# Start phase of the step kernel: layer-0 shift and scale computed as four tensor-engine products from one weight layout, with a new load order and a new split of the modulation work

A Trainium2 kernel in Tile, reviewed for correctness before it was run.

## The reference

~~~python
import jax, jax.numpy as jnp
from jax import lax
import numpy as np
D_MODEL = 1024
BATCH = 1
SEQ = 128
DEPTH = 2
DEC_BATCH = 1
DEC_SEQ = 512
PAST_LEN = 128
GRID_W = 64
NA_HEADS = 8
NA_HEAD_DIM = 64
NA_WIDTH = NA_HEADS * NA_HEAD_DIM
NA_ROWS = 8
NA_COLS = 16
NA_SCALE = NA_HEAD_DIM ** -0.5
MLA_HEADS = 8
MLA_NOPE = 64
MLA_ROPE = 32
MLA_V = 64
MLA_WIDTH = MLA_HEADS * MLA_V
Q_LORA = 256
KV_LORA = 128
MLA_SCALE = (MLA_NOPE + MLA_ROPE) ** -0.5
ROPE_THETA = 10000.0
Q_BLOCK = 128
FN_GROUPS = 4
FN_GROUP_W = 128
FN_WIDTH = FN_GROUPS * FN_GROUP_W
EPS = 1e-6
SPLIT_SIZES = (3 * NA_WIDTH, NA_WIDTH, Q_LORA, KV_LORA, MLA_ROPE, MLA_WIDTH, FN_WIDTH, FN_WIDTH, 3 * D_MODEL)
SPLIT_POINTS = tuple(sum(SPLIT_SIZES[:i + 1]) for i in range(len(SPLIT_SIZES) - 1))
D_IN = sum(SPLIT_SIZES)
kernel_name = 'hybrid_flow_natten_mla_fnet_step'
def rms_norm(x, g):
    xf = x.astype(jnp.float32)
    y = xf * lax.rsqrt(jnp.mean(xf * xf, axis=-1, keepdims=True) + EPS)
    return (y * g.astype(jnp.float32)).astype(x.dtype)
def axial_rope_tables(n, dtype):
    t = jnp.arange(n, dtype=jnp.int32)
    row = (t // GRID_W).astype(jnp.float32)
    col = (t % GRID_W).astype(jnp.float32)
    half = MLA_ROPE // 2
    inv_freq = ROPE_THETA ** (-jnp.arange(0, half, 2, dtype=jnp.float32) / half)
    ar = row[:, None] * inv_freq[None, :]
    ac = col[:, None] * inv_freq[None, :]
    ang = jnp.concatenate([ar, ar, ac, ac], axis=-1)
    return jnp.cos(ang).astype(dtype), jnp.sin(ang).astype(dtype)
def _rotate_half(z):
    z1, z2 = jnp.split(z, 2, axis=-1)
    return jnp.concatenate([-z2, z1], axis=-1)
def apply_axial_rope(x, cos, sin):
    xr, xc = jnp.split(x, 2, axis=-1)
    rot = jnp.concatenate([_rotate_half(xr), _rotate_half(xc)], axis=-1)
    return x * cos + rot * sin
def branch_inputs(x, cond, w_ada, b_ada, norm_g, w_in):
    shift, scale, gate = jnp.split(jax.nn.silu(cond) @ w_ada + b_ada, 3, axis=-1)
    xm = rms_norm(x, norm_g) * (1.0 + scale) + shift
    parts = jnp.split(xm @ w_in, SPLIT_POINTS, axis=-1)
    return gate, parts
def merge_branches(o_na, o_mla, o_fn, gate_na, gate_mla, gate_fn, merge_logits,
                   w_o_na, w_o_mla, w_o_fourier, w_out):
    g_na, g_mla, g_fn = jnp.split(jax.nn.sigmoid(merge_logits), 3, axis=-1)
    merged = (g_na * ((o_na * jax.nn.silu(gate_na)) @ w_o_na)
              + g_mla * ((o_mla * jax.nn.silu(gate_mla)) @ w_o_mla)
              + g_fn * ((o_fn * jax.nn.silu(gate_fn)) @ w_o_fourier))
    return merged @ w_out
def dense_attend(q, k, v):
    s = jnp.einsum('bqhd,bkhd->bhqk', q, k).astype(jnp.float32) * NA_SCALE
    p = jax.nn.softmax(s, axis=-1).astype(v.dtype)
    return jnp.einsum('bhqk,bkhd->bqhd', p, v)
def neighbourhood_attend(q, k, v, k_ctx, v_ctx, bias_table):
    B, N = q.shape[0], q.shape[1]
    rows = N // GRID_W
    kr = min(NA_ROWS, rows)
    r = np.arange(rows)
    row_start = np.clip(r - kr // 2, 0, rows - kr)
    row_idx = row_start[:, None] + np.arange(kr)[None, :]
    dr = row_idx - r[:, None]
    col = np.arange(GRID_W)
    col_start = np.clip(col - NA_COLS // 2, 0, GRID_W - NA_COLS)
    dc = col[None, :] - col[:, None]
    col_in = (col[None, :] >= col_start[:, None]) & (col[None, :] < col_start[:, None] + NA_COLS)
    bias = bias_table[:, (dr + NA_ROWS - 1)[:, None, :, None],
                      np.clip(dc + NA_COLS - 1, 0, 2 * NA_COLS - 2)[None, :, None, :]]
    qg = q.reshape(B, rows, GRID_W, NA_HEADS, NA_HEAD_DIM)
    kg = k.reshape(B, rows, GRID_W, NA_HEADS, NA_HEAD_DIM)[:, row_idx]
    vg = v.reshape(B, rows, GRID_W, NA_HEADS, NA_HEAD_DIM)[:, row_idx]
    s_loc = jnp.einsum('brchd,brijhd->bhrcij', qg, kg).astype(jnp.float32) * NA_SCALE + bias.astype(jnp.float32)[None]
    s_loc = jnp.where(col_in[:, None, :], s_loc, -jnp.inf)
    s_loc = s_loc.reshape(B, NA_HEADS, rows, GRID_W, kr * GRID_W)
    s_ctx = jnp.einsum('brchd,blhd->bhrcl', qg, k_ctx).astype(jnp.float32) * NA_SCALE
    p = jax.nn.softmax(jnp.concatenate([s_loc, s_ctx], axis=-1), axis=-1).astype(v.dtype)
    n_loc = kr * GRID_W
    o = (jnp.einsum('bhrck,brkhd->brchd', p[..., :n_loc], vg.reshape(B, rows, n_loc, NA_HEADS, NA_HEAD_DIM))
         + jnp.einsum('bhrcl,blhd->brchd', p[..., n_loc:], v_ctx))
    return o.reshape(B, N, NA_WIDTH)
def mla_queries(q_lat, q_norm_g, w_uq):
    q = rms_norm(q_lat, q_norm_g) @ w_uq
    q = q.reshape(q.shape[0], q.shape[1], MLA_HEADS, MLA_NOPE + MLA_ROPE)
    return q[..., :MLA_NOPE], q[..., MLA_NOPE:]
def mla_keys_values(ckv, w_ukv):
    kv = (ckv @ w_ukv).reshape(ckv.shape[0], ckv.shape[1], MLA_HEADS, MLA_NOPE + MLA_V)
    return kv[..., :MLA_NOPE], kv[..., MLA_NOPE:]
def mla_attend(q_nope, q_rope, k_nope, k_rope, v):
    s = (jnp.einsum('bqhd,bkhd->bhqk', q_nope, k_nope)
         + jnp.einsum('bqhr,bkr->bhqk', q_rope, k_rope))
    p = jax.nn.softmax(s.astype(jnp.float32) * MLA_SCALE, axis=-1).astype(v.dtype)
    return jnp.einsum('bhqk,bkhd->bqhd', p, v)
def mla_blockwise_attend(q_nope, q_rope, k_nope, k_rope, v):
    B, N = q_nope.shape[0], q_nope.shape[1]
    nb = N // Q_BLOCK
    qn = q_nope.reshape(B, nb, Q_BLOCK, MLA_HEADS, MLA_NOPE).transpose(1, 0, 2, 3, 4)
    qr = q_rope.reshape(B, nb, Q_BLOCK, MLA_HEADS, MLA_ROPE).transpose(1, 0, 2, 3, 4)
    o = lax.map(lambda a: mla_attend(a[0], a[1], k_nope, k_rope, v), (qn, qr))
    return o.transpose(1, 0, 2, 3, 4).reshape(B, N, MLA_WIDTH)
def fourier_mix(u):
    B, N = u.shape[0], u.shape[1]
    ug = u.astype(jnp.float32).reshape(B, N, FN_GROUPS, FN_GROUP_W)
    y = jnp.fft.fft2(ug, axes=(1, 3), norm='ortho').real
    return y.reshape(B, N, FN_WIDTH).astype(u.dtype)
def context_layer(x, c_ctx, w_ada, b_ada, norm_g, w_in, q_norm_g, kv_norm_g, w_uq, w_ukv,
                  w_o_na, w_o_mla, w_o_fourier, w_out):
    B, N = x.shape[0], x.shape[1]
    gate, parts = branch_inputs(x, c_ctx, w_ada, b_ada, norm_g, w_in)
    qkv, gate_na, q_lat, ckv_raw, k_rope, gate_mla, u_fn, gate_fn, merge_logits = parts
    q, k, v = [t.reshape(B, N, NA_HEADS, NA_HEAD_DIM) for t in jnp.split(qkv, 3, axis=-1)]
    o_na = dense_attend(q, k, v).reshape(B, N, NA_WIDTH)
    ckv = rms_norm(ckv_raw, kv_norm_g)
    q_nope, q_rope = mla_queries(q_lat, q_norm_g, w_uq)
    k_nope, v_mla = mla_keys_values(ckv, w_ukv)
    o_mla = mla_attend(q_nope, q_rope, k_nope, k_rope, v_mla).reshape(B, N, MLA_WIDTH)
    o_fn = fourier_mix(u_fn)
    out = merge_branches(o_na, o_mla, o_fn, gate_na, gate_mla, gate_fn, merge_logits,
                         w_o_na, w_o_mla, w_o_fourier, w_out)
    return x + gate * out, k, v, ckv, k_rope
def latent_layer(x, c, na_k_ctx, na_v_ctx, ckv_ctx, krope_ctx, cos, sin,
                 w_ada, b_ada, norm_g, w_in, q_norm_g, kv_norm_g, w_uq, w_ukv, na_bias,
                 w_o_na, w_o_mla, w_o_fourier, w_out):
    B, N = x.shape[0], x.shape[1]
    gate, parts = branch_inputs(x, c[:, None, :], w_ada, b_ada, norm_g, w_in)
    qkv, gate_na, q_lat, ckv_raw, k_rope, gate_mla, u_fn, gate_fn, merge_logits = parts
    q, k, v = [t.reshape(B, N, NA_HEADS, NA_HEAD_DIM) for t in jnp.split(qkv, 3, axis=-1)]
    o_na = neighbourhood_attend(q, k, v, na_k_ctx, na_v_ctx, na_bias)
    ckv = rms_norm(ckv_raw, kv_norm_g)
    q_nope, q_rope = mla_queries(q_lat, q_norm_g, w_uq)
    q_rope = apply_axial_rope(q_rope, cos[:, None, :], sin[:, None, :])
    k_rope = apply_axial_rope(k_rope, cos, sin)
    k_nope_lat, v_lat = mla_keys_values(ckv, w_ukv)
    k_nope_ctx, v_ctx = mla_keys_values(ckv_ctx, w_ukv)
    k_nope_all = jnp.concatenate([k_nope_lat, k_nope_ctx], axis=1)
    k_rope_all = jnp.concatenate([k_rope, krope_ctx], axis=1)
    v_all = jnp.concatenate([v_lat, v_ctx], axis=1)
    o_mla = mla_blockwise_attend(q_nope, q_rope, k_nope_all, k_rope_all, v_all)
    o_fn = fourier_mix(u_fn)
    out = merge_branches(o_na, o_mla, o_fn, gate_na, gate_mla, gate_fn, merge_logits,
                         w_o_na, w_o_mla, w_o_fourier, w_out)
    return x + gate * out
def setup_inputs(seed: int = 0) -> dict:
    key = jax.random.key(seed)
    ks = jax.random.split(key, 24)
    def nrm(k, shape, scale):
        return jax.random.normal(k, shape, jnp.float32) * scale
    return {
        'x_prompt': nrm(ks[0], (BATCH, SEQ, D_MODEL), 1.0),
        'x_sample': nrm(ks[1], (DEC_BATCH, DEC_SEQ, D_MODEL), 1.0),
        'cache_na_k': nrm(ks[2], (DEC_BATCH, DEPTH, PAST_LEN, NA_HEADS, NA_HEAD_DIM), 1.0),
        'cache_na_v': nrm(ks[3], (DEC_BATCH, DEPTH, PAST_LEN, NA_HEADS, NA_HEAD_DIM), 1.0),
        'cache_mla_ckv': nrm(ks[4], (DEC_BATCH, DEPTH, PAST_LEN, KV_LORA), 1.0),
        'cache_mla_krope': nrm(ks[5], (DEC_BATCH, DEPTH, PAST_LEN, MLA_ROPE), 1.0),
        'c': nrm(ks[6], (DEC_BATCH, D_MODEL), 1.0),
        'c_ctx': nrm(ks[7], (D_MODEL,), 1.0),
        'w_ada': nrm(ks[8], (DEPTH, D_MODEL, 3 * D_MODEL), 0.2 * D_MODEL ** -0.5),
        'b_ada': nrm(ks[9], (DEPTH, 3 * D_MODEL), 0.01),
        'norm_g': 1.0 + nrm(ks[10], (DEPTH, D_MODEL), 0.05),
        'w_in': nrm(ks[11], (DEPTH, D_MODEL, D_IN), D_MODEL ** -0.5),
        'q_norm_g': 1.0 + nrm(ks[12], (DEPTH, Q_LORA), 0.05),
        'kv_norm_g': 1.0 + nrm(ks[13], (DEPTH, KV_LORA), 0.05),
        'w_uq': nrm(ks[14], (DEPTH, Q_LORA, MLA_HEADS * (MLA_NOPE + MLA_ROPE)), Q_LORA ** -0.5),
        'w_ukv': nrm(ks[15], (DEPTH, KV_LORA, MLA_HEADS * (MLA_NOPE + MLA_V)), KV_LORA ** -0.5),
        'na_bias': nrm(ks[16], (DEPTH, NA_HEADS, 2 * NA_ROWS - 1, 2 * NA_COLS - 1), 0.1),
        'w_o_na': nrm(ks[17], (DEPTH, NA_WIDTH, D_MODEL), NA_WIDTH ** -0.5),
        'w_o_mla': nrm(ks[18], (DEPTH, MLA_WIDTH, D_MODEL), MLA_WIDTH ** -0.5),
        'w_o_fourier': nrm(ks[19], (DEPTH, FN_WIDTH, D_MODEL), FN_WIDTH ** -0.5),
        'w_out': nrm(ks[20], (DEPTH, D_MODEL, D_MODEL), D_MODEL ** -0.5),
        'final_norm_g': 1.0 + nrm(ks[21], (D_MODEL,), 0.05),
    }
def reference(x_prompt, x_sample, cache_na_k, cache_na_v, cache_mla_ckv, cache_mla_krope, c, c_ctx,
              w_ada, b_ada, norm_g, w_in, q_norm_g, kv_norm_g, w_uq, w_ukv, na_bias,
              w_o_na, w_o_mla, w_o_fourier, w_out, final_norm_g):
    h_ctx = x_prompt
    h_lat = x_sample
    cos, sin = axial_rope_tables(x_sample.shape[1], x_sample.dtype)
    ks_na, vs_na, ckvs, krs = [], [], [], []
    for l in range(DEPTH):
        h_ctx, k_l, v_l, ckv_l, kr_l = context_layer(
            h_ctx, c_ctx, w_ada[l], b_ada[l], norm_g[l], w_in[l], q_norm_g[l], kv_norm_g[l],
            w_uq[l], w_ukv[l], w_o_na[l], w_o_mla[l], w_o_fourier[l], w_out[l])
        ks_na.append(k_l)
        vs_na.append(v_l)
        ckvs.append(ckv_l)
        krs.append(kr_l)
        h_lat = latent_layer(
            h_lat, c, cache_na_k[:, l], cache_na_v[:, l], cache_mla_ckv[:, l], cache_mla_krope[:, l],
            cos, sin, w_ada[l], b_ada[l], norm_g[l], w_in[l], q_norm_g[l], kv_norm_g[l],
            w_uq[l], w_ukv[l], na_bias[l], w_o_na[l], w_o_mla[l], w_o_fourier[l], w_out[l])
    y_prompt = rms_norm(h_ctx, final_norm_g)
    y_sample = rms_norm(h_lat, final_norm_g)
    new_na_k = jnp.stack(ks_na, axis=1)
    new_na_v = jnp.stack(vs_na, axis=1)
    new_mla_ckv = jnp.stack(ckvs, axis=1)
    new_mla_krope = jnp.stack(krs, axis=1)
    return (y_prompt, y_sample, new_na_k, new_na_v, new_mla_ckv, new_mla_krope)
_drawn_inputs = setup_inputs
def setup_inputs(seed=0):
    import zlib
    import numpy as np
    out = dict(_drawn_inputs(seed))
    spreads = {}
    factors = {'cache_na_k': 8.0,
     'cache_na_v': 8.0,
     'cache_mla_ckv': 8.0,
     'cache_mla_krope': 8.0,
     'b_ada': 3.914,
     'q_norm_g': 8.0,
     'w_uq': 8.0,
     'w_ukv': 5.632,
     'na_bias': 64.0,
     'w_o_na': 5.67,
     'w_o_mla': 5.684}
    for name, (base, spread) in spreads.items():
        noise = np.random.default_rng([zlib.crc32(name.encode()), seed]).standard_normal(out[name].shape)
        drawn = base * np.exp(spread * noise) if base else spread * noise
        out[name] = __import__('jax').numpy.asarray(drawn.astype(out[name].dtype))
    for name, factor in factors.items():
        out[name] = (out[name] * factor).astype(out[name].dtype)
    return out
~~~

## The kernel before

This version passed the check below.

Parts that the change does not touch are left out, as marked.

~~~python
from contextlib import ExitStack
import numpy as np
import concourse.bass as bass
import concourse.tile as tile
from concourse import mybir
from concourse._compat import with_exitstack
from concourse.masks import make_identity
F32 = mybir.dt.float32
F32R = mybir.dt.float32r
AF = mybir.ActivationFunctionType
ALU = mybir.AluOpType
AX = mybir.AxisListType
L = 2
D = 1024
KD = D // 128
NL, NC, NP = 512, 128, 128
T = NL + NC
H2 = T // 2
HEADS, HD = 8, 64
QL, KVL, ROPE = 256, 128, 32
GW = 64
ROWS = 8
EPS = 1e-6
NLAT = 3
NS = 1
NF = (5, 4, 0, 0)
LOP = range(5)
KU = ("ql1",)
ML = (1, 1, 0)
ME = (0, 2, 0)
MO = (0, 0, 0, 0, 2)
AE = (0, 0, 0, 1)
AO = (0, 0, 0, 0)
NP4 = 1
ORD = "ASBSUPCUDSSSSUSS"
MB1, MB2 = 0, 6
MLA_SCALE = (HD + ROPE) ** -0.5
NA_SCALE = HD ** -0.5
NH = 264
UC = 272
WU = 4 * UC
HALVES = ((0, H2), (H2, T))
C_Q, C_K, C_V, C_GNA = 0, 512, 1024, 1536
C_QL, C_CKV, C_KR, C_GMLA = 2048, 2304, 2432, 2464
C_U, C_GFN, C_LOG = 2976, 3488, 4000
GROUP_KEYS = ((0, 1), (0, 1, 2), (1, 2, 3), (2, 3))
GROUP_COL = (0, 0, 256, 384)
GROUP_N = (384, 512, 512, 384)
GROUP_BIAS = (256, 640, 768, 0)
GROUP_TILES = (("p", 0, 1), ("p", 0, 1, 2), (1, 2, 3, "p"), (2, 3, "p"))
def unit_list():
    u = ["ckv", "ql0", "ql1"]
    for c in range(2):
        u += [f"gfn{2 * c}", f"gfn{2 * c + 1}"]
    u += [f"mp{p}" for p in range(4)]
    for b in range(3):
        u += [f"lg{b}{m}" for m in range(KD)]
        u += [f"op{b}{i}" for i in range(KD // 2)]
    u += [f"gmla{p}" for p in range(4)]
    u += [f"v{c}{k}" for c in range(2) for k in range(2)]
    u += [f"q{p}" for p in range(4)] + [f"k{p}" for p in range(4)] + [f"gna{p}" for p in range(4)]
    u += [f"wo{m}" for m in range(KD)]
    return {n: i for i, n in enumerate(u)}
UNITS = unit_list()
@with_exitstack
def step_kernel(ctx: ExitStack, tc: tile.TileContext, io):
    nc = tc.nc
    act, dve, pool, pe, sp = nc.scalar, nc.vector, nc.gpsimd, nc.tensor, nc.sync
    sb = ctx.enter_context(tc.tile_pool(name="sb", bufs=1))
    ps = ctx.enter_context(tc.tile_pool(name="ps", bufs=1, space=bass.MemoryType.PSUM))
    dr = ctx.enter_context(tc.tile_pool(name="dr", bufs=1, space=bass.MemoryType.DRAM))
    BUFS = dict(xh=8, xl=8, wr=3, wh=3, wl=3, a=2, q=4, k=6, m=7, v=8, p=9, pt=6, t=4, l=2, lt=3, sc=1, ob=2, gt=1, fh=1, st=14)
    SIZE = dict(xh=T, xl=T, wr=WU, wh=WU, wl=WU, q=T, k=896, m=T, v=512, p=T, pt=512, t=T, l=T, lt=T, ob=T, gt=T, fh=512, sc=1024, st=8, a=512)
    count = [0]
    def tl(tag, shape, dt=F32):
        count[0] += 1
        return sb.tile(shape, dt, name=f"{tag}{count[0]}", tag=tag, bufs=BUFS[tag])
    def sb_t(tag, dt=F32, n=None):
        return tl(tag, [128, n or SIZE[tag]], dt)
    def psum(tag):
        count[0] += 1
        if tag == "s":
            return ps.tile([128, 2, 512], F32, name=f"s{count[0]}", tag="s", bufs=1)
        return ps.tile([128, 512], F32, name=f"{tag}{count[0]}", tag=tag, bufs={"g": 3, "pt": 2, "o": 1}[tag])
    ident = sb.tile([128, 128], F32, name="ident")
    make_identity(nc, ident)
    onesr = sb.tile([128, 128], F32R, name="onesr")
    ones = onesr.bitcast(F32)
    pool.memset(ones, 1.0)
    vecs = sb.tile([128, L, 12], F32, name="vecs")
    fing = sb.tile([128, KD], F32, name="fing")
    bada = sb.tile([128, L, 24], F32, name="bada")
    rtk = sb.tile([128, 2, 128], F32, name="rtk")
    gate_d = dr.tile([3, KD, 128, T], F32, name="gate_d")
    br_d = dr.tile([3, 4, 128, T], F32, name="br_d")
    h_d = dr.tile([KD, 128, T], F32, name="h_d")
    def unit(l, name, n=1024):
        src = io["wu"][l, int(name[1:])] if name[0] == "u" else io["wt"][l, UNITS[name], :, :n]
        r = sb_t("wr")
        sp.dma_start(out=r[:, :n], in_=src)
        wh, wl = sb_t("wh", F32R), sb_t("wl", F32R)
        act.activation(out=wh[:, :n], in_=r[:, :n], func=AF.Copy)
        pool.tensor_tensor(out=wl[:, :n], in0=r[:, :n], in1=wh[:, :n].bitcast(F32), op=ALU.subtract)
        return wh, wl
    def load(shape_n, src, tag="l"):
        t = sb_t(tag)
        d = t[:, :shape_n]
        if chain:
            with tc.issue_after(chain[0]):
                i = sp.dma_start(out=d, in_=src)
        else:
            i = sp.dma_start(out=d, in_=src)
        chain[:] = [i.ins]
        return t
    chain = []
    def split(hi, lo, src, e="dve"):
        act.activation(out=hi, in_=src, func=AF.Copy)
        (pool if e == "pool" else dve).tensor_tensor(out=lo, in0=src, in1=hi.bitcast(F32), op=ALU.subtract)
    def mm3(out, pairs):
        n = len(pairs)
        for i, (ah, al, bh, bl) in enumerate(pairs):
            pe.matmul(out, ah, bh, start=i == 0, stop=False)
            pe.matmul(out, ah, bl, start=False, stop=False)
            pe.matmul(out, al, bh, start=False, stop=i == n - 1)
    def gemm_t(w, xs, nk, evac, off=0, spans=HALVES):
        wh, wl = w
        for i, (a, b) in enumerate(spans):
# ... lines 128 to 132 left out
    def rsqrt(sums, inv, w, y, view=lambda z: z):
# ... lines 134 to 136 left out
        dve.scalar_tensor_tensor(out=y, in0=w, scalar=1.5, in1=y, op0=ALU.add, op1=ALU.mult)
    def rms(tiles, inv, y, spans, banks=None):
        eps = EPS / inv / 128
        for (a, b) in spans:
            n = b - a
            acc = None
            for i, h in enumerate(tiles):
                s = sb_t("t")
                act.activation(out=s[:, :n], in_=h[:, a:b], func=AF.Square)
                if acc is None:
                    acc = s
                elif n <= 512 and i == len(tiles) - 1:
                    last = s
                elif i == 1:
                    dve.scalar_tensor_tensor(out=acc[:, :n], in0=acc[:, :n], scalar=eps, in1=s[:, :n], op0=ALU.add, op1=ALU.add)
                else:
                    dve.tensor_tensor(out=acc[:, :n], in0=acc[:, :n], in1=s[:, :n], op=ALU.add)
            if len(tiles) == 1:
                dve.tensor_scalar(acc[:, :n], acc[:, :n], eps, None, ALU.add)
            w = sb_t("t")
            if banks:
                halves = [(psum(t), slice(i * n // 2, (i + 1) * n // 2)) for i, t in enumerate(banks)]
                for (s, c) in halves:
                    pe.matmul(s[:, :n // 2], ones, acc[:, c], start=True, stop=True)
                for (s, c) in halves:
                    rsqrt(s[:, :n // 2], inv, w[:, c], y[:, a + c.start:a + c.stop])
                continue
            s = psum("s")
            if n <= 512:
                pe.matmul(s[:, 0, :n], ones, acc[:, :n], start=True, stop=False)
                pe.matmul(s[:, 0, :n], ones, last[:, :n], start=False, stop=True)
                rsqrt(s[:, 0, :n], inv, w[:, :n], y[:, a:b])
            else:
                hi, lo = sb_t("t", F32R), sb_t("t", F32R)
                split(hi, lo, acc)
                for i in range(2):
                    c = slice(i * n // 2, (i + 1) * n // 2)
                    pe.matmul(s[:, i, :n // 2], onesr, hi[:, c], start=True, stop=False)
                    pe.matmul(s[:, i, :n // 2], onesr, lo[:, c], start=False, stop=True)
                rsqrt(s[:, :, :n // 2], inv, w[:, :n], y[:, a:b], lambda z: z.rearrange("p (a b) -> p a b", a=2))
        return y
    def silu(gate, g, a, b):
        act.activation(out=gate[:, a:b], in_=g, func=AF.Tanh, scale=0.5)
        dve.scalar_tensor_tensor(out=gate[:, a:b], in0=gate[:, a:b], scalar=1.0, in1=g, op0=ALU.add, op1=ALU.mult)
    mod = sb.tile([128, L, 2, 24], F32, name="mod")
    am = sb.tile([128, L, 2, KD], F32, name="am")
    def silu2(dst, src):
        act.activation(out=dst, in_=src, func=AF.Tanh, scale=0.5)
        dve.scalar_tensor_tensor(out=dst, in0=dst, scalar=1.0, in1=src, op0=ALU.add, op1=ALU.mult)
    def finish_scale(l):
        for i in range(2):
            dve.scalar_tensor_tensor(out=am[:, l, i], in0=mod[:, l, i, 8:16], scalar=1.0, in1=vecs[:, l, 0:8],
                                     op0=ALU.add, op1=ALU.mult)
    def later_conditioning():
        for l, n0, n1 in ((0, 16, 24), (1, 0, 24)):
            for kc in range(2):
                sc = sb_t("sc").rearrange("p (i c) -> p i c", i=2)
                for i in range(2):
                    r = sb_t("t")[:, :512]
                    sp.dma_start(out=r, in_=io["cond"][i, kc * 512:(kc + 1) * 512].partition_broadcast(128))
                    silu2(sc[:, i], r)
                for n in range(n0, n1):
                    w = sb_t("a")
                    sp.dma_start(out=w, in_=io["wada"][l, kc, :, n])
                    for i in range(2):
                        col = mod[:, l, i, n:n + 1]
                        dve.tensor_tensor_reduce(
                            out=junk, in0=w, in1=sc[:, i], scale=0.5, scalar=bada[:, l, n:n + 1] if kc == 0 else col,
                            op0=ALU.mult, op1=ALU.add, accum_out=col)
                    yield
            if l == 1:
                finish_scale(1)
    def modulate(l, k, h, y, xs, spans, e="dve"):
        for (a, b) in spans:
            t = sb_t("t")
            parts = [(s, e, i) for (s, e, i) in ((a, min(b, NL), 0), (max(a, NL), b, 1)) if s < e]
            for (s, e_, i) in parts:
                dve.scalar_tensor_tensor(out=t[:, s:e_], in0=h[:, s:e_], scalar=am[:, l, i, k:k + 1], in1=y[:, s:e_],
                                         op0=ALU.mult, op1=ALU.mult)
            if e == "pool":
                for (s, e_, i) in parts:
                    act.activation(out=t[:, s:e_], in_=t[:, s:e_], func=AF.Identity, bias=mod[:, l, i, k:k + 1])
                split(xs[0][k][:, a:b], xs[1][k][:, a:b], t[:, a:b], "pool")
                continue
            for (s, e_, i) in parts:
                act.activation(out=xs[0][k][:, s:e_], in_=t[:, s:e_], func=AF.Identity, bias=mod[:, l, i, k:k + 1])
            for (s, e_, i) in parts:
                dve.scalar_tensor_tensor(out=xs[1][k][:, s:e_], in0=t[:, s:e_], scalar=mod[:, l, i, k:k + 1],
                                         in1=xs[0][k][:, s:e_].bitcast(F32), op0=ALU.add, op1=ALU.subtract)
    def h_tiles():
        return [sb_t("p") for k in range(KD)]
    def x_tiles():
        return [sb_t("xh", F32R) for _ in range(KD)], [sb_t("xl", F32R) for _ in range(KD)]
    SP5 = ((0, 384), (384, T))
    junk = sb.tile([128, 512], mybir.dt.bfloat16, name="junk")
    def start():
        h = h_tiles()
        y = sb_t("p")
        cc = sb.tile([128, 2, KD, 2], F32, name="cc")
        rows = [sb_t("xl") for _ in range(4)]
        small = [(cc[:, 0], io["condT"])]
        small += [(rows[j][0:1, :512], io["cond"][j // 2:j // 2 + 1, (j % 2) * 512:(j % 2 + 1) * 512]) for j in range(4)]
        small += [(vecs, io["vecs"]), (bada, io["bada"])]
        for k in range(KD):
            sp.dma_start(out=h[k], in_=io["xt"][k])
            if k < len(small):
                sp.dma_start(out=small[k][0], in_=small[k][1])
        silu2(cc[:, 1], cc[:, 0])
        sil = []
        for j in range(4):
            g = psum("g" if j < 3 else "o")
            pe.matmul(g, ones[0:1], rows[j][0:1, :512], start=True, stop=True)
            t = sb_t("m", F32, 512)
            act.activation(out=t, in_=g, func=AF.Tanh, scale=0.5)
            dve.scalar_tensor_tensor(out=t, in0=t, scalar=1.0, in1=g, op0=ALU.add, op1=ALU.mult)
            sil.append(t)
        hg, gb = (sb.tile([128, KD], F32, name=n) for n in ("hg", "gb"))
        dve.tensor_scalar(hg, vecs[:, 0, 0:8], 0.5, None, ALU.mult)
        dve.scalar_tensor_tensor(out=gb, in0=bada[:, 0, 8:16], scalar=1.0, in1=vecs[:, 0, 0:8], op0=ALU.add, op1=ALU.mult)
        rms(h, 1.0 / D, y, ((0, T),), ("pt", "pt"))
        sc = psum("s")
        ws = []
        space = iter(["pt"] * 6 + ["q"] * 4 + ["lt"] * 5 + ["k"] + ["v"] * 8 + ["l"] * 2 + ["ob"] * 2 + ["gt"] + ["k"] * 4)
        wsc, wsh = [[], []], {}
        def load_scale(hf, ks):
            for k in ks:
                wsc[hf].append(sb_t(next(space))[:, :512])
                sp.dma_start(out=wsc[hf][k], in_=io["wsc"][hf, k])
        def load_shift(n):
            wsh[n] = [sb_t(next(space)) for _ in range(2)]
            for hf in range(2):
                sp.dma_start(out=wsh[n][hf][:, :512], in_=io["wsh"][n - NS, :, hf * 512:(hf + 1) * 512])
        def products(ws, n, col, n0):
            for k in range(KD):
                pe.matmul(sc[0:2, 0, :n * 128], cc[:, 1, k], ws[k], start=k == 0, stop=k == KD - 1)
            row = sb_t("fh")
            act.activation(out=row[0:2, :n * 128], in_=sc[0:2, 0, :n * 128], func=AF.Copy)
            for i in range(n):
                pe.transpose(sc[:, 1, col + 2 * i:col + 2 * i + 2], row[0:2, i * 128:(i + 1) * 128], ident[0:2, 0:2])
            for i in range(n):
                src, m = sc[:, 1, col + 2 * i:col + 2 * i + 2], n0 + i
                if col == 16:
                    dve.tensor_scalar(mod[:, 0, :, m], src, 0.5, bada[:, 0, m:m + 1], ALU.mult, ALU.add)
                else:
                    dve.tensor_scalar(am[:, 0, :, m], src, hg[:, m:m + 1], gb[:, m:m + 1], ALU.mult, ALU.add)
        def shift(n):
            for i in range(2):
                for hf in range(2):
                    col = mod[:, 0, i, n:n + 1]
                    dve.tensor_tensor_reduce(out=junk, in0=wsh[n][hf][:, :512], in1=sil[2 * i + hf], scale=0.5,
                                             scalar=bada[:, 0, n:n + 1] if hf == 0 else col,
                                             op0=ALU.mult, op1=ALU.add, accum_out=col)
        wsp = []
        def start_unit(name):
            if name not in KU:
                w = unit(0, name)
                return [[z[:, n * 128:(n + 1) * 128] for n in range(KD)] for z in w]
            r = sb_t("wr")
            sp.dma_start(out=r[:, :1024], in_=io["wt"][0, UNITS[name]])
            out = [[], []]
            for i in range(2):
                hi, lo = sb_t("k", F32R)[:, :512], sb_t("k", F32R)[:, :512]
                split(hi, lo, r[:, i * 512:(i + 1) * 512], "pool")
                for z, o in ((hi, out[0]), (lo, out[1])):
                    o += [z[:, n * 128:(n + 1) * 128] for n in range(4)]
            return out
        later_shifts, names = iter(range(NS, KD)), iter(("ckv", "ql0", "ql1"))
        for o in ORD:
            if o in "ABCD":
                hf, q = divmod("ABCD".index(o), 2)
                load_scale(hf, range(4 * q, 4 * q + 4))
            elif o == "S":
                n = next(later_shifts, None)
                if n is not None:
                    load_shift(n)
            elif o == "U":
                ws.append(start_unit(next(names)))
            else:
                for k in range(KD if NS else 0):
                    wsp.append(sb_t("xh")[:, :NS * 128])
                    sp.dma_start(out=wsp[k], in_=io["wsp"][k])
        for n in later_shifts:
            load_shift(n)
        products(wsc[0], 4, 0, 0)
        if NS:
            products(wsp, NS, 16, 0)
        products(wsc[1], 4, 8, 4)
        xs = x_tiles()
        acc = [[psum("g"), psum("g")], [psum("g"), psum("o")], [psum("pt"), psum("pt")]]
        for n in range(KD):
            if n >= NS:
                shift(n)
            modulate(0, n, h[n], y, xs, ((0, T),), "pool" if n in LOP else "dve")
            for u in range(3):
                hi, lo = ws[u][0][n], ws[u][1][n]
                for i, (a, b) in enumerate(HALVES):
                    o = acc[u][i][:, :H2]
                    pe.matmul(o, hi, xs[0][n][:, a:b], start=n == 0, stop=False)
                    pe.matmul(o, lo, xs[0][n][:, a:b], start=False, stop=False)
                    pe.matmul(o, hi, xs[1][n][:, a:b], start=False, stop=n == KD - 1)
        for t, n in ((rtk, "ropek"), (fing, "fing")):
            sp.dma_start(out=t, in_=io[n])
        return xs, acc
    h_src = io["xt"]
    xs, acc0 = start()
    order = []
    anchor = []
    for l in range(L):
        def logits(i):
            b, m = divmod(i, KD)
            g = sb_t("lt")
            gemm_t(unit(l, f"lg{b}{m}"), xs, KD,
                   lambda p, s, e: act.activation(out=g[:, s:e], in_=p, func=AF.Tanh, scale=0.5))
            act.dma_start(out=gate_d[b, m], in_=g)
        def project(b, m, w, br):
            g = load(T, gate_d[b, m], ("p", "lt", "ob")[b])
            def fin(p, s, e):
                i = dve.scalar_tensor_tensor(out=g[:, s:e], in0=g[:, s:e], scalar=1.0, in1=p, op0=ALU.add, op1=ALU.mult)
                anchor[:] = [i.ins]
            gemm_t(w, br, 4, fin, off=(m % 2) * 512)
            return g
        ck, cp = sb_t("p"), load(NP, io["ckvT"][l])
        raw = sb_t("p")
        raws = [sb_t("p"), sb_t("p")]
        if l == 0:
            for u, r in enumerate([raw] + raws):
                for i, (a, b) in enumerate(HALVES):
                    act.activation(out=r[:, a:b], in_=acc0[u][i][:, :H2], func=AF.Copy)
        else:
            ws = [unit(l, "ckv"), unit(l, "ql0"), unit(l, "ql1")]
            for sp5 in SP5:
                for w, r in zip(ws, [raw] + raws):
                    gemm_t(w, xs, KD, lambda p, s, e: act.activation(out=r[:, s:e], in_=p, func=AF.Copy), spans=(sp5,))
        y = sb_t("t")
        rms([raw], 1.0 / KVL, y, ((0, T),))
        dve.scalar_tensor_tensor(out=ck, in0=raw, scalar=vecs[:, l, 10:11], in1=y, op0=ALU.mult, op1=ALU.mult)
        sp.dma_start(out=io["o_ckv"][l], in_=ck[:, NL:])
        ckh, ckl = sb_t("k", F32R), sb_t("k", F32R)
        def lay_keys(hi, lo, new, past, r):
            for (a, src) in ((0, new[r, :NL]), (NL, past[r, :NP]), (T, new[r, NL:T])):
                split(hi[r, a:a + src.shape[1]], lo[r, a:a + src.shape[1]], src)
        lay_keys(ckh, ckl, ck, cp, slice(0, 128))
        y = sb_t("t")
        rms(raws, 1.0 / QL, y, ((0, T),))
        qs = ([], [])
        for i in range(2):
            dve.scalar_tensor_tensor(out=raws[i], in0=raws[i], scalar=vecs[:, l, 8 + i:9 + i], in1=y,
                                     op0=ALU.mult, op1=ALU.mult)
            a, b = sb_t("m", F32R), sb_t("m", F32R)
            split(a, b, raws[i])
            qs[0].append(a)
            qs[1].append(b)
        KH = [sb_t("k", F32R), sb_t("k", F32R)]
        KL = [sb_t("k", F32R), sb_t("k", F32R)]
        krt = sb.tile([128, 5, ROPE], F32, name=f"krt{l}", tag="krt")
        def rotary_key():
            kp = load(NP, io["krT"][l])
            sp.dma_start(out=io["o_kr"][l], in_=krt[:, 4])
            w, d = sb_t("t"), sb_t("t")
            a, b = w[:, 0:160], w[:, 160:288]
            dve.tensor_tensor(out=a[:, 0:128], in0=krt[:, 0:4].rearrange("p t d -> p (t d)"), in1=rtk[:, 0], op=ALU.mult)
            halves = lambda z: z.rearrange("p (n h d) -> p n h d", h=2, d=8)
            kv, sv, bv = halves(krt[:, 0:4].rearrange("p t d -> p (t d)")), halves(rtk[:, 1]), halves(b)
            for i in range(2):
                dve.tensor_tensor(out=bv[:, :, i], in0=kv[:, :, 1 - i], in1=sv[:, :, i], op=ALU.mult)
            dve.tensor_tensor(out=a[:, 0:128], in0=a[:, 0:128], in1=b, op=ALU.add)
            dve.tensor_copy(out=a[:, 128:160], in_=krt[:, 4])
            dve.tensor_copy(out=d.rearrange("p (t r d) -> p t r d", r=4, d=ROPE),
                            in_=a.rearrange("p (t r d) -> p t r d", r=1, d=ROPE).to_broadcast([128, 5, 4, ROPE]))
            s = psum("s")
            for tt in range(5):
                pe.transpose(s[:, tt // 4, (tt % 4) * 128:(tt % 4 + 1) * 128], d[:, tt * 128:(tt + 1) * 128], ident)
            for e in range(2):
                r = slice(64, 128) if e == 0 else slice(0, 64)
                for (c, x) in ((0, s[r, 0, :NL]), (NL, kp[r, :NP]), (T, s[r, 1, :NC])):
                    n = x.shape[1]
                    split(KH[e][r, c:c + n], KL[e][r, c:c + n], x)
        later = later_conditioning() if l == 0 else iter(())
        def some_later(n):
            for _ in range(n):
                with tc.issue_after(anchor[0]):
                    next(later, None)
        dtab = []
        for j in range(4):
            r = load(2 * NH, io["dft"][j])
            a, b = sb_t("p", F32R), sb_t("p", F32R)
            split(a[:, :2 * NH], b[:, :2 * NH], r[:, :2 * NH], "pool")
            dtab.append((a, b))
        ctab = []
        for j, src in enumerate((io["dftc"], io["chan"])):
            r = load(256, src)
            a = sb_t("v", F32R)
            split(a[:, :256], a[:, 256:], r[:, :256], "pool")
# ... lines 430 to 472 left out
        def norm_p(P, total):
            r = sb_t("st")
            dve.reciprocal(r[:, 0:1], total)
            dve.tensor_scalar(P, P, r[:, 0:1], None, ALU.mult)
        def finish_head(O, ob, e, n, c0):
            a, b = (0, 64) if e == 0 else (64, 128)
            o, p = (64, 128) if e == 0 else (0, 64)
# ... lines 480 to 490 left out
        def ctx_s(score):
# ... lines 492 to 496 left out
            P = sb_t("p")
# ... lines 498 to 502 left out
        def ctx_pv(P, V, ob):
# ... lines 504 to 508 left out
            O = psum("o")
# ... lines 510 to 520 left out
        def pv(keys, ob, e):
            O = psum("o")
# ... lines 523 to 531 left out
            finish_head(O, ob, e, NL, 0)
        def put_v(v, src):
            vv = v.rearrange("p (q b d) -> p q b d", b=4, d=64)
            hi, lo = vv[:, :, 0::3, :], vv[:, :, 1:3, :]
            split(hi, lo, src.rearrange("p (q e d) -> p q e d", e=2, d=64))
        def head_v(v, p, e):
            c = (2 * (p % 2) + e) * 128
            return v[:, c:c + 128]
        def finish_branch(b, p, ob, gate_unit):
            gt = sb_t("gt")
            gemm_t(unit(l, gate_unit), xs, KD, lambda p_, s, e: silu(gt, p_, s, e))
# ... lines 543 to 577 left out
        def mla_s(i):
            e = i % 2
            qh, ql = mq[i]
            P = []
# ... lines 582 to 594 left out
        def mla_cs(p):
            tq, tk_ = slice(NL, T), slice(T, T + NC)
            return ctx_s(lambda out, e: mm3(out, [(mq[2 * p + e][0][:, tq], mq[2 * p + e][1][:, tq],
                                                   KH[e][:, tk_], KL[e][:, tk_])]))
        def mla_pv(i, P, ob):
            p, e = divmod(i, 2)
            pv([(head_v(Vm[j], p, e), [(g, P[g][:, j * 128:(j + 1) * 128]) for g in range(4)], 0, 512)
# ... lines 602 to 623 left out
        def na_qk(p):
# ... lines 625 to 636 left out
            gemm_t(unit(l, f"q{p}"), xs, KD, ev_q)
            def put_k(src, c):
                n = src.shape[1]
                for e in range(2):
# ... lines 641 to 660 left out
        def na_s(i):
# ... lines 662 to 665 left out
            P = []
# ... lines 667 to 684 left out
        def na_cs(p):
            return ctx_s(lambda out, e: na_mm(out, p, e, slice(NL, T), slice(768, 896)))
        def na_pv(i, P, ob):
            p, e = divmod(i, 2)
            keys = []
# ... lines 690 to 704 left out
        P = {0: mla_s(0)}
# ... lines 706 to 734 left out
        P = {0: na_s(0)}
# ... lines 736 to 826 left out
def _dft_tables():
    perm = _perm()
    n = np.arange(NL)
    ang = 2 * np.pi * ((n[:, None] * n[None, :]) % NL) / NL
    sc = 1.0 / np.sqrt(NL * 128.0)
    cc = (np.cos(ang) * sc)[perm][:, perm[:NH]]
    ss = (np.sin(ang) * sc)[perm][:, perm[:NH]]
    lat = np.concatenate([cc, ss], axis=1).reshape(4, 128, 2 * NH)
    m = np.arange(128)
    a2 = 2 * np.pi * ((m[:, None] * m[None, :]) % 128) / 128
    ctx = np.concatenate([np.cos(a2), np.sin(a2)], axis=1)
    return lat.astype(np.float32), (ctx / 128.0).astype(np.float32), ctx.astype(np.float32)
_PARTNER = np.array([(i // 16) * 16 + (i % 16 + 8) % 16 for i in range(ROPE)])
def _rope_tables():
    t = np.arange(NL)
    row, col = (t // GW).astype(np.float32), (t % GW).astype(np.float32)
    half = ROPE // 2
    f = (np.float32(10000.0) ** (-np.arange(0, half, 2, dtype=np.float32) / np.float32(half))).astype(np.float32)
    ar, ac = row[:, None] * f, col[:, None] * f
    ang = np.concatenate([ar, ar, ac, ac], axis=-1).astype(np.float64)
    sign = np.where(np.arange(ROPE) % 16 < 8, -1.0, 1.0)
    perm = _perm()
    cos, sin = np.cos(ang)[perm].T, (np.sin(ang) * sign)[perm].T
    one, zero = np.ones((ROPE, NC)), np.zeros((ROPE, NC))
    A, B = np.concatenate([cos, one], 1), np.concatenate([sin, zero], 1)
    N = np.ones((64, T))
    s = MLA_SCALE
    q = np.stack([np.concatenate([N, A, B]) * s, np.concatenate([A, B, N]) * s])
    k = np.stack([z.T.reshape(4, 128, ROPE).transpose(1, 0, 2).reshape(128, -1) for z in (cos, sin)], axis=1)
    return q.astype(np.float32), np.ascontiguousarray(k.astype(np.float32))
def _bias_index():
    t = np.arange(NL)
    c, r = t // ROWS, t % ROWS
    dr = r[None, :] - r[:, None] + ROWS - 1
    dc = np.clip(c[None, :] - c[:, None] + 15, 0, 30)
    cs = np.clip(c - 8, 0, GW - 16)
    ok = (c[None, :] >= cs[:, None]) & (c[None, :] < cs[:, None] + 16)
    return dr, dc, ok
def _lay_w(w, cols):
    return w[:, cols].reshape(-1, 128, len(cols)).transpose(1, 0, 2).reshape(128, -1)
def layout(i):
    f = {k: np.asarray(v) for k, v in i.items()}
    perm = _perm()
    o = {}
    x = np.concatenate([f["x_sample"][0][perm], f["x_prompt"][0]], axis=0)
    o["xt"] = np.ascontiguousarray(x.T).reshape(KD, 128, T)
    wt = np.zeros((L, len(UNITS), 128, 1024), np.float32)
    wu = np.zeros((L, 4, 128, WU), np.float32)
    ar = np.arange
    for l in range(L):
        w = f["w_in"][l]
        def put(name, a):
            wt[l, UNITS[name], :, :a.shape[1]] = a
        put("ckv", _lay_w(w, C_CKV + ar(128)))
        for j in range(2):
            put(f"ql{j}", _lay_w(w, C_QL + j * 128 + ar(128)))
        for c in range(2):
            for k in range(2):
                cols = np.concatenate([C_U + c * 256 + ar(256), C_KR + c * 16 + ar(16)])
                wu[l, 2 * c + k] = _lay_w(w[k * 512:(k + 1) * 512], cols)
                put(f"v{c}{k}", _lay_w(w[k * 512:(k + 1) * 512], C_V + c * 256 + ar(256)))
        for p in range(4):
            put(f"gfn{p}", _lay_w(w, C_GFN + p * 128 + ar(128)))
            put(f"gmla{p}", _lay_w(w, C_GMLA + p * 128 + ar(128)))
            put(f"gna{p}", _lay_w(w, C_GNA + p * 128 + ar(128)))
            put(f"q{p}", _lay_w(w, C_Q + p * 128 + ar(128)))
            put(f"k{p}", _lay_w(w, C_K + p * 128 + ar(128)))
            parts = []
            for e in range(2):
                b = (2 * p + e) * 96
                nope, A, B = b + ar(64), b + 64 + ar(32), b + 64 + _PARTNER
                parts.append(_lay_w(f["w_uq"][l], np.concatenate([nope, A, B] if e == 0 else [A, B, nope])))
            b = 2 * p * 128
            parts.append(f["w_ukv"][l][:, np.concatenate([b + ar(64), b + 128 + ar(64)])])
            if p % 2 == 0:
                parts.append(f["w_ukv"][l][:, np.concatenate([b + q * 128 + 64 + ar(64) for q in range(4)])])
            put(f"mp{p}", np.concatenate(parts, axis=1))
        for b, nm in enumerate(("w_o_fourier", "w_o_mla", "w_o_na")):
            col = C_LOG + (2, 1, 0)[b] * D
            for m in range(KD):
                put(f"lg{b}{m}", _lay_w(w, col + m * 128 + ar(128)))
            for q in range(KD // 2):
                put(f"op{b}{q}", np.concatenate([_lay_w(f[nm][l], (2 * q + z) * 128 + ar(128)) for z in range(2)], axis=1))
        for m in range(KD):
            put(f"wo{m}", _lay_w(f["w_out"][l], m * 128 + ar(128)))
    o["wt"], o["wu"] = wt, wu
    o["wada"] = np.ascontiguousarray(f["w_ada"].reshape(L, 2, 512, 24, 128).transpose(0, 1, 4, 3, 2))
    o["bada"] = np.ascontiguousarray(f["b_ada"].reshape(L, 24, 128).transpose(2, 0, 1))
    w0 = f["w_ada"][0]
    o["wsc"] = np.ascontiguousarray(w0[:, D:2 * D].reshape(KD, 128, 2, 512).transpose(2, 0, 1, 3))
    o["wsp"] = np.ascontiguousarray(w0[:, :max(NS, 1) * 128]).reshape(KD, 128, -1)
    o["wsh"] = np.ascontiguousarray(w0[:, NS * 128:D].T).reshape(KD - NS, 128, D)
    o["cond"] = np.stack([f["c"][0], f["c_ctx"]])
    o["condT"] = np.ascontiguousarray(o["cond"].reshape(2, KD, 128).transpose(2, 1, 0))
    vecs = np.zeros((128, L, 12), np.float32)
    vecs[:, :, 0:8] = f["norm_g"].reshape(L, 8, 128).transpose(2, 0, 1)
    vecs[:, :, 8:10] = f["q_norm_g"].reshape(L, 2, 128).transpose(2, 0, 1)
    vecs[:, :, 10] = f["kv_norm_g"].T
    o["vecs"] = vecs
    o["fing"] = np.ascontiguousarray(f["final_norm_g"].reshape(KD, 128).T)
    o["ckvT"] = np.ascontiguousarray(f["cache_mla_ckv"][0].transpose(0, 2, 1))
    kr = f["cache_mla_krope"][0].transpose(0, 2, 1)
    o["krT"] = np.concatenate([kr] * 4, axis=1)
    o["navc"] = np.ascontiguousarray(f["cache_na_v"][0].reshape(L, NP, 512))
    o["nakT"] = np.ascontiguousarray(f["cache_na_k"][0].reshape(L, NP, 512).transpose(0, 2, 1))
    dr, dc, ok = _bias_index()
    tab = f["na_bias"]
    bias = np.zeros((L, HEADS, 128, 1280), np.float32)
    for g in range(4):
        b0 = GROUP_BIAS[g]
        for s, j in enumerate(GROUP_TILES[g]):
            if j == "p":
                continue
            q, k = slice(g * 128, (g + 1) * 128), slice(j * 128, (j + 1) * 128)
            bias[..., b0 + s * 128:b0 + (s + 1) * 128] = np.where(ok[q, k], tab[:, :, dr[q, k], dc[q, k]], np.float32(-1e30))
    o["bias"] = np.ascontiguousarray(bias.reshape(L, HEADS, 128, 2, 640).transpose(0, 1, 3, 2, 4))
    o["dft"], o["dftc"], o["chan"] = _dft_tables()
    o["rope"], o["ropek"] = _rope_tables()
    return o
OUTS = {"o_y": (KD, 128, T), "o_nak": (L, 512, NC), "o_nav": (L, NC, 512), "o_ckv": (L, KVL, NC), "o_kr": (L, NC, ROPE)}
def unlayout(r):
    y = r["o_y"].reshape(D, T).T
    inv = np.argsort(_perm())
    ys = np.ascontiguousarray(y[:NL][inv])[None]
    yp = np.ascontiguousarray(y[NL:])[None]
    nak = np.ascontiguousarray(r["o_nak"].transpose(0, 2, 1)).reshape(1, L, NC, HEADS, HD)
    nav = r["o_nav"].reshape(1, L, NC, HEADS, HD)
    ckv = np.ascontiguousarray(r["o_ckv"].transpose(0, 2, 1))[None]
    kr = r["o_kr"][None]
    return yp, ys, nak, nav, ckv, kr
def kernel(**inputs):
    import concourse.bacc as _bacc
    from concourse.bass_utils import run_bass_kernel_spmd as _run
    nc = _bacc.Bacc("TRN2", target_bir_lowering=False, num_devices=1, dynamic_dma_scratch_size=1024)
    arrays = layout(inputs)
    io = {k: nc.dram_tensor(k, a.shape, F32, kind="ExternalInput").ap() for k, a in arrays.items()}
    io.update({k: nc.dram_tensor(k, s, F32, kind="ExternalOutput").ap() for k, s in OUTS.items()})
    with tile.TileContext(nc, schedule_with_timeline_sim=True) as tc:
        step_kernel(tc, io)
    r = _run(nc, [arrays], core_ids=[0])
    return unlayout(r.results[0])
~~~

## The change

The start phase now computes all of layer 0's shift and scale vectors as four 512-wide fp32 products of silu(cond) with w_ada, replacing a mix of tensor-engine scales and vector-engine reductions for the shifts. One host array, `wad0`, holds the four blocks in the order of use. The first two products run before modulation, and the last two are issued behind the second and third rounds of the first projections, so their weights may arrive late. The load string `ORD` and the pool/vector split `LOP` are retuned to match.

~~~diff
--- before.py
+++ after.py
@@ -21,19 +21,18 @@
 GW = 64
 ROWS = 8
 EPS = 1e-6
 NLAT = 3
-NS = 1
 NF = (5, 4, 0, 0)
-LOP = range(5)
+LOP = (1, 3, 5)
 KU = ("ql1",)
 ML = (1, 1, 0)
 ME = (0, 2, 0)
 MO = (0, 0, 0, 0, 2)
 AE = (0, 0, 0, 1)
 AO = (0, 0, 0, 0)
 NP4 = 1
-ORD = "ASBSUPCUDSSSSUSS"
+ORD = "XUABUEFUCDGH"
 MB1, MB2 = 0, 6
 MLA_SCALE = (HD + ROPE) ** -0.5
 NA_SCALE = HD ** -0.5
 NH = 264
@@ -232,62 +231,44 @@
     def start():
         h = h_tiles()
         y = sb_t("p")
         cc = sb.tile([128, 2, KD, 2], F32, name="cc")
-        rows = [sb_t("xl") for _ in range(4)]
-        small = [(cc[:, 0], io["condT"])]
-        small += [(rows[j][0:1, :512], io["cond"][j // 2:j // 2 + 1, (j % 2) * 512:(j % 2 + 1) * 512]) for j in range(4)]
-        small += [(vecs, io["vecs"]), (bada, io["bada"])]
-        for k in range(KD):
-            sp.dma_start(out=h[k], in_=io["xt"][k])
-            if k < len(small):
-                sp.dma_start(out=small[k][0], in_=small[k][1])
+        sp.dma_start(out=cc[:, 0], in_=io["condT"])
         silu2(cc[:, 1], cc[:, 0])
-        sil = []
-        for j in range(4):
-            g = psum("g" if j < 3 else "o")
-            pe.matmul(g, ones[0:1], rows[j][0:1, :512], start=True, stop=True)
-            t = sb_t("m", F32, 512)
-            act.activation(out=t, in_=g, func=AF.Tanh, scale=0.5)
-            dve.scalar_tensor_tensor(out=t, in0=t, scalar=1.0, in1=g, op0=ALU.add, op1=ALU.mult)
-            sil.append(t)
         hg, gb = (sb.tile([128, KD], F32, name=n) for n in ("hg", "gb"))
-        dve.tensor_scalar(hg, vecs[:, 0, 0:8], 0.5, None, ALU.mult)
-        dve.scalar_tensor_tensor(out=gb, in0=bada[:, 0, 8:16], scalar=1.0, in1=vecs[:, 0, 0:8], op0=ALU.add, op1=ALU.mult)
-        rms(h, 1.0 / D, y, ((0, T),), ("pt", "pt"))
-        sc = psum("s")
         ws = []
-        space = iter(["pt"] * 6 + ["q"] * 4 + ["lt"] * 5 + ["k"] + ["v"] * 8 + ["l"] * 2 + ["ob"] * 2 + ["gt"] + ["k"] * 4)
-        wsc, wsh = [[], []], {}
-        def load_scale(hf, ks):
+        space = iter(["pt"] * 6 + ["q"] * 4 + ["m"] * 6 + ["v"] * 8 + ["lt"] * 3 + ["l"] * 2 + ["ob"] * 2 + ["k"])
+        wad = {}
+        def load_ada(i, ks):
             for k in ks:
-                wsc[hf].append(sb_t(next(space))[:, :512])
-                sp.dma_start(out=wsc[hf][k], in_=io["wsc"][hf, k])
-        def load_shift(n):
-            wsh[n] = [sb_t(next(space)) for _ in range(2)]
-            for hf in range(2):
-                sp.dma_start(out=wsh[n][hf][:, :512], in_=io["wsh"][n - NS, :, hf * 512:(hf + 1) * 512])
-        def products(ws, n, col, n0):
+                t = sb_t(next(space))[:, :512]
+                sp.dma_start(out=t, in_=io["wad0"][i, k])
+                wad.setdefault(i, []).append(t)
+        def load_x():
+            sp.dma_start(out=vecs, in_=io["vecs"])
+            sp.dma_start(out=bada, in_=io["bada"])
             for k in range(KD):
-                pe.matmul(sc[0:2, 0, :n * 128], cc[:, 1, k], ws[k], start=k == 0, stop=k == KD - 1)
+                sp.dma_start(out=h[k], in_=io["xt"][k])
+            dve.tensor_scalar(hg, vecs[:, 0, 0:8], 0.5, None, ALU.mult)
+            dve.scalar_tensor_tensor(out=gb, in0=bada[:, 0, 8:16], scalar=1.0, in1=vecs[:, 0, 0:8], op0=ALU.add, op1=ALU.mult)
+        def products(j, behind=None):
+            g = psum("g") if j == 1 else sc[:, 0]
+            for k in range(KD):
+                if behind is None:
+                    pe.matmul(g[0:2], cc[:, 1, k], wad[j][k], start=k == 0, stop=k == KD - 1)
+                else:
+                    with tc.issue_after(behind):
+                        pe.matmul(g[0:2], cc[:, 1, k], wad[j][k], start=k == 0, stop=k == KD - 1)
             row = sb_t("fh")
-            act.activation(out=row[0:2, :n * 128], in_=sc[0:2, 0, :n * 128], func=AF.Copy)
-            for i in range(n):
-                pe.transpose(sc[:, 1, col + 2 * i:col + 2 * i + 2], row[0:2, i * 128:(i + 1) * 128], ident[0:2, 0:2])
-            for i in range(n):
-                src, m = sc[:, 1, col + 2 * i:col + 2 * i + 2], n0 + i
-                if col == 16:
+            act.activation(out=row[0:2], in_=g[0:2], func=AF.Copy)
+            for i in range(4):
+                pe.transpose(sc[:, 1, 8 * j + 2 * i:8 * j + 2 * i + 2], row[0:2, i * 128:(i + 1) * 128], ident[0:2, 0:2])
+            for i in range(4):
+                src, m = sc[:, 1, 8 * j + 2 * i:8 * j + 2 * i + 2], 4 * (j // 2) + i
+                if j % 2:
                     dve.tensor_scalar(mod[:, 0, :, m], src, 0.5, bada[:, 0, m:m + 1], ALU.mult, ALU.add)
                 else:
                     dve.tensor_scalar(am[:, 0, :, m], src, hg[:, m:m + 1], gb[:, m:m + 1], ALU.mult, ALU.add)
-        def shift(n):
-            for i in range(2):
-                for hf in range(2):
-                    col = mod[:, 0, i, n:n + 1]
-                    dve.tensor_tensor_reduce(out=junk, in0=wsh[n][hf][:, :512], in1=sil[2 * i + hf], scale=0.5,
-                                             scalar=bada[:, 0, n:n + 1] if hf == 0 else col,
-                                             op0=ALU.mult, op1=ALU.add, accum_out=col)
-        wsp = []
         def start_unit(name):
             if name not in KU:
                 w = unit(0, name)
                 return [[z[:, n * 128:(n + 1) * 128] for n in range(KD)] for z in w]
@@ -299,42 +280,34 @@
                 split(hi, lo, r[:, i * 512:(i + 1) * 512], "pool")
                 for z, o in ((hi, out[0]), (lo, out[1])):
                     o += [z[:, n * 128:(n + 1) * 128] for n in range(4)]
             return out
-        later_shifts, names = iter(range(NS, KD)), iter(("ckv", "ql0", "ql1"))
+        names = iter(("ckv", "ql0", "ql1"))
         for o in ORD:
-            if o in "ABCD":
-                hf, q = divmod("ABCD".index(o), 2)
-                load_scale(hf, range(4 * q, 4 * q + 4))
-            elif o == "S":
-                n = next(later_shifts, None)
-                if n is not None:
-                    load_shift(n)
+            if o == "X":
+                load_x()
             elif o == "U":
                 ws.append(start_unit(next(names)))
             else:
-                for k in range(KD if NS else 0):
-                    wsp.append(sb_t("xh")[:, :NS * 128])
-                    sp.dma_start(out=wsp[k], in_=io["wsp"][k])
-        for n in later_shifts:
-            load_shift(n)
-        products(wsc[0], 4, 0, 0)
-        if NS:
-            products(wsp, NS, 16, 0)
-        products(wsc[1], 4, 8, 4)
+                j, q = divmod("ABEFCDGH".index(o), 2)
+                load_ada(j, range(4 * q, 4 * q + 4))
+        sc = psum("s")
+        rms(h, 1.0 / D, y, ((0, T),), ("pt", "pt"))
+        products(0)
+        products(1)
         xs = x_tiles()
         acc = [[psum("g"), psum("g")], [psum("g"), psum("o")], [psum("pt"), psum("pt")]]
         for n in range(KD):
-            if n >= NS:
-                shift(n)
+            if n in (2, 3):
+                products(n, last.ins)
             modulate(0, n, h[n], y, xs, ((0, T),), "pool" if n in LOP else "dve")
             for u in range(3):
                 hi, lo = ws[u][0][n], ws[u][1][n]
                 for i, (a, b) in enumerate(HALVES):
                     o = acc[u][i][:, :H2]
                     pe.matmul(o, hi, xs[0][n][:, a:b], start=n == 0, stop=False)
                     pe.matmul(o, lo, xs[0][n][:, a:b], start=False, stop=False)
-                    pe.matmul(o, hi, xs[1][n][:, a:b], start=False, stop=n == KD - 1)
+                    last = pe.matmul(o, hi, xs[1][n][:, a:b], start=False, stop=n == KD - 1)
         for t, n in ((rtk, "ropek"), (fing, "fing")):
             sp.dma_start(out=t, in_=io[n])
         return xs, acc
     h_src = io["xt"]
@@ -912,11 +885,9 @@
     o["wt"], o["wu"] = wt, wu
     o["wada"] = np.ascontiguousarray(f["w_ada"].reshape(L, 2, 512, 24, 128).transpose(0, 1, 4, 3, 2))
     o["bada"] = np.ascontiguousarray(f["b_ada"].reshape(L, 24, 128).transpose(2, 0, 1))
     w0 = f["w_ada"][0]
-    o["wsc"] = np.ascontiguousarray(w0[:, D:2 * D].reshape(KD, 128, 2, 512).transpose(2, 0, 1, 3))
-    o["wsp"] = np.ascontiguousarray(w0[:, :max(NS, 1) * 128]).reshape(KD, 128, -1)
-    o["wsh"] = np.ascontiguousarray(w0[:, NS * 128:D].T).reshape(KD - NS, 128, D)
+    o["wad0"] = np.ascontiguousarray(w0[:, :2 * D].reshape(KD, 128, 4, 512).transpose(2, 0, 1, 3)[[2, 0, 3, 1]])
     o["cond"] = np.stack([f["c"][0], f["c_ctx"]])
     o["condT"] = np.ascontiguousarray(o["cond"].reshape(2, KD, 128).transpose(2, 1, 0))
     vecs = np.zeros((128, L, 12), np.float32)
     vecs[:, :, 0:8] = f["norm_g"].reshape(L, 8, 128).transpose(2, 0, 1)
~~~

## The check

The check is the build for the chip, then a run in the instruction-level simulator with its race detector on. The run must end, and the outputs must be finite and agree with the reference within bounds. The ways it can end:

A. it passes
B. a data race: two accesses to the same memory (SBUF, PSUM or DRAM) that nothing orders, a PSUM bank conflict among them
C. a semaphore race: a wait that different increments can meet, or an increment or clear that is not ordered with a wait and can change what the wait sees
D. deadlock or hang: instructions wait on each other for ever, whether the build finds the cycle, the simulator stops, or the run times out
E. NaN or inf turns up in an output or on the way
F. wrong values: finite, but they differ from the reference by more than the check allows
G. a read of memory that was never written or still holds another tile's data, or an access out of bounds
H. the build refuses the kernel: no space, an operand or instruction that the hardware rules do not allow, or a check of the builder such as low-precision accumulation
I. the chip stops the program with an error

## The review, before the run

**Block and column mapping.** `w0[:, :2 * D]` in 512-column blocks is shift-low, shift-high, scale-low, scale-high. `[[2, 0, 3, 1]]` makes j=0 scale-low, j=1 shift-low, j=2 scale-high and j=3 shift-high. `products` writes `mod` for odd j and `am` otherwise, at `m = 4 * (j // 2) + i`, which agrees. `"ABEFCDGH".index` sends E,F to j=1 and C,D to j=2. Each first half precedes its second half in `ORD`, so `wad[j][k]` is chunk k. `condT` uses the same k chunks.

**Arithmetic.** `silu2` gives 2·silu. `hg` is 0.5·g and `gb` is (1+b)·g, so `am` is (1+scale)·g. `mod` is 0.5·product plus `bada[:, 0, m]`. Both are right.

**Time of use.** Rounds 0–3 need columns 0–3, made by `products(0)` and `products(1)`. Round 4 first needs columns 4–7, which rounds 2 and 3 write earlier in the code. No column is read unwritten. `vecs`, `bada` and `h` are loaded by `load_x` before `hg`, `gb` and `rms`.

**SBUF slots.** `space` has 6+4+6+8+3+2+2+1 = 32 entries for 4×8 tiles.
- Against `BUFS`: pt 6/6, q 4/4, m 6/7, v 8/8, lt 3/3, l 2/2, ob 2/2.
- k takes four for `ql1` and one here, 5 of 6.
- wr holds three units of 3, wh and wl two of 3, p nine of 9.
- Until `products(3)`, the only other tags requested are t, fh, xh and xl. None is an exhausted weight tag.
- The first later claimant of l is `cp`, after `start()`. Its wait on `products(3)` closes no cycle.
- Every tile has at least 512 columns.

**fh, one slot.** Each `row` waits for the four transposes of the preceding row, which are earlier in the code.

**PSUM.** `products(1)` takes one g bank and `acc` asks for three more from three slots. The last waits for the ACT copy into `row`, which is earlier. The two pt banks come back after `rsqrt`. During the rounds six banks hold open sums and `sc` holds the other two, 8 in all. The Trainium skill's "PSUM — Partial Sum Buffer" says that a starting matmul clears written-bits only in its own bank and written quadrants. `start=k == 0` in `sc[:, 0]` therefore cannot disturb the projection sums. Rewriting `sc[:, 0]` for j=2 and j=3 is ordered behind the ACT copy of the previous product by tracked accesses.

**Bank 1 of `sc`.** Transposes use columns 8j..8j+7, and the vector engine reads just those. A later j's transpose shares the bank with an earlier j's read. The framework serialises same-bank pairs of two engines within one tile, and the earlier version relied on the same pattern.

**Ordering edge.** This place deserves the least trust: `products(n, last.ins)`. At n=2, `last` is the final matmul of round 1; at n=3, that of round 2. Both precede the product in the code and run on the same engine, so the edge points backward. Round 1 depends only on `products(0)` and `products(1)`. Even if `am` and `mod` were tracked as whole tiles, all dependencies would still follow program order. `.ins` is already used on vector and DMA results with `issue_after`.

**Names.** `NS`, `wsc`, `wsp`, `wsh`, `rows` and `sil` have no surviving use in the visible code. `cond` and `junk` remain for `later_conditioning`. `sc` is bound before `products` is called.

**Numerics and legality.** fp32 matmuls of [128,2] by [128,512] were already used for the scales, and transposes of [2,128] keep their shapes. `LOP = (1, 3, 5)` selects between two existing paths, each giving a rounded high part and a matching residual.

**What remains.** An unseen use of `NS`, or a small numeric shift enlarged by the sharp softmax inputs, cannot be excluded entirely.

Chances: A 87%, B 2%, C 1%, D 3%, E 1%, F 2%, G 1%, H 2%, I 1%.

Forecast: A

## The result

The version passed the check. It also gave the right result on a Trainium2 chip.

## Why

The version passed the check and also gave the right result on a Trainium2 chip. No run with a part left out is shown, so the reasons below come from reading the code.

**Column order.** `wad0` reorders four 512-column blocks with `[[2, 0, 3, 1]]`, giving scale-low, shift-low, scale-high, shift-high. `products` sends odd j to `mod` and even j to `am`, at `m = 4 * (j // 2) + i`. The two orders agree. Swapping the first two entries of the list would have put shifts where scales belong: finite but wrong (not run).

**Late columns.** Rounds 0 to 3 read columns 0–3, written by `products(0)` and `products(1)` before the loop. Round 4 is the first to read a column from `products(2)` and `products(3)`, which stand at the top of rounds 2 and 3. Written after round 4's `modulate`, the same calls would have left that round reading columns of `am` and `mod` that nothing had filled (not run).

**PSUM.** The pool holds s (2 banks), g (3), pt (2) and o (1), eight in all. During the rounds `acc` keeps six open and `sc` keeps the other two. `g = psum("g") if j == 1 else sc[:, 0]` lets only `products(1)` take a g bank, and its copy into `row` frees that bank before round 0 needs the third one.

Had j=2 also taken a g bank, the holders would be the three g tiles of `acc`, first written in round 0. The waiter would be `products(2)`, at the top of round 2, later in the code. The holders are released only after round 7, and round 4 on the way there needs the columns of `products(2)`. That is a cycle (not run).

**SBUF slots.** The 32 entries of `space` match the 32 weight tiles, and each tag stays within `BUFS`; k reaches 5 of 6 with the four `ql1` tiles. The late weights, C, D, G and H, sit in v, lt, l, ob and k. No step up to `products(3)` asks for those tags again.

The older version put `wsp` in xh, which was safe because it was consumed before round 0. All eight weights of `products(2)` in xh would have held its eight slots first. Round 0, the waiter, would have needed them for `xs`, while `products(2)` is ordered behind round 1. That is a cycle too (not run).

**The ordering edge.** `products(n, last.ins)` at n=2 points at the final matmul of round 1, and at n=3 at that of round 2. Both are earlier in the code and on the same engine, and neither round waits for the product placed behind it, so the edge closes no cycle.

**Accumulation groups.** The products for j=0, 2 and 3 start with `start=k == 0` in bank 0 of `sc`, apart from the six open sums, so their clearing of written-bits cannot touch them. `products(1)` starts in a g bank before any of those sums opens, since round 0 needs its column 0. The next product into bank 0 of `sc` must wait for `act.activation(out=row[0:2], in_=g[0:2], func=AF.Copy)`.

**Numerics.** Seven of the eight shift chunks moved from vector reductions to fp32 matmuls (the first already was one), and `LOP` changed which chunks take the pool path. Both paths store a rounded high part and its residual. The outputs stayed within bounds; the size of the remaining error is not shown.

**Not settled.** No run shows which of these arrangements is needed for correctness and which only for time. The edge from `issue_after` in particular may matter only for speed.

## On a chip

A simulator run follows one timing, while on the chip a PSUM bank collision or a group that inherits stale written-bits depends on the real overlap and on what earlier kernels left; the Trainium skill's "PSUM — Partial Sum Buffer" describes both. Here a chip run was also right, which supports the bank separation and the `start` flags in the code, though one reported result does not cover every timing or state.

## The review in hindsight

The review forecast A, and that was right. Two steps decided it. One matched each column to its time of use: "Round 4 first needs columns 4–7, which rounds 2 and 3 write earlier in the code." The other counted banks and slots: six open sums plus `sc` make 8, and 32 `space` entries cover 32 weight tiles.

It singled out `products(n, last.ins)` as least trusted and closed it by placing `last` in an earlier round on the same engine. Its open point about an unseen use of `NS` is answered by the pass: no line that ran still needed the name. Its point about a numeric shift enlarged by sharp softmax inputs is answered only as far as the bounds of the check go.

The review did not say why the late weights could not have taken the xh slots that the older version used, a neighbouring design that by reading would have formed a cycle (not run).

## What to carry to other kernels

When work is moved from before a loop into its trips, list for each result the first trip that reads it and the trip that now writes it. Then check that the moved work takes no slot or bank that the loop holds open to its end. For an added ordering edge, check that its target is earlier in the code and does not depend on the new work, a wait for a slot or bank that the new work releases included. When a host array is permuted, follow each block through the permutation, the load index and the destination index.
